# A change to a kernel

A Trainium2 kernel in raw Bass. Each change is traced through the code before it is run; then its result is given, and at the end why.

## The inputs

From the reference program:

~~~python
D_MODEL = 1024
BATCH = 1
SEQ = 256
DEPTH = 2
N_MIXERS = 2
HEAD_DIM = 64
N_HEADS = D_MODEL // HEAD_DIM
MIX_WIDTH = N_HEADS * HEAD_DIM
N_KV_A = max(1, N_HEADS // 8)
N_KV_B = max(1, N_HEADS // 4)
WINDOW = 128
MOBA_BLOCK = 256
MOBA_TOPK = 3
MOBA_Q_CHUNK = 16
ROPE_THETA = 10000.0
NORM_EPS = 1e-5
NEG = -1e30
N_LAYERS_A = (DEPTH + 1) // 2
N_LAYERS_B = DEPTH // 2
IN_A = 2 * MIX_WIDTH + 2 * N_KV_A * HEAD_DIM
IN_B = 2 * MIX_WIDTH + 2 * N_KV_B * HEAD_DIM
N_ATTN_HEADS = 8
N_KV_HEADS = 2
GQA_GROUP = N_ATTN_HEADS // N_KV_HEADS
ATTN_WIDTH = N_ATTN_HEADS * HEAD_DIM
KV_WIDTH = N_KV_HEADS * HEAD_DIM
ROPE_DIM = HEAD_DIM // 4
ROPE_THETA_2 = 500000.0
DILATED_PATTERNS = ((128, 1), (512, 4), (2048, 16))
ATTN_BLOCK = 128
SSM_HEAD_DIM = 64
SSM_HEADS = 16
SSM_INNER = SSM_HEADS * SSM_HEAD_DIM
SSM_GROUPS = 2
D_STATE = 128
CONV_WIDTH = 4
CHUNK = 128
CONV_CH = SSM_INNER + 2 * SSM_GROUPS * D_STATE
MIX_WIDTH_2 = ATTN_WIDTH + SSM_INNER
Q_END = ATTN_WIDTH
def setup_inputs(seed=0):
    out = dict(first_inputs(seed))
    for name, value in second_inputs(seed + 1).items():
        if name != "x":
            out[name + "_2"] = value
    return out
def setup_inputs(seed=0):
    import zlib
    import numpy as np
    out = dict(_drawn_inputs(seed))
    spreads = {}
    factors = {'norm_g': 4.859,
     'conv_b_2': 4.152,
     'ssm_norm_2': 2.849,
     'norm_ffn_2': 3.151,
     'final_norm_2': 2.86}
    for name, (base, spread) in spreads.items():
        noise = np.random.default_rng([zlib.crc32(name.encode()), seed]).standard_normal(out[name].shape)
        drawn = base * np.exp(spread * noise) if base else spread * noise
        out[name] = __import__('jax').numpy.asarray(drawn.astype(out[name].dtype))
    for name, factor in factors.items():
        out[name] = (out[name] * factor).astype(out[name].dtype)
    return out
~~~

## The kernel

This version passes the check below. Parts that the changes do not touch are left out, as marked.

~~~python
import math
from contextlib import ExitStack
import numpy as np
import concourse.bass as bass
from concourse import mybir
F32 = mybir.dt.float32
F32R = mybir.dt.float32r
BF16 = mybir.dt.bfloat16
I32 = mybir.dt.int32
ALU = mybir.AluOpType
ACT = mybir.ActivationFunctionType
AXX = mybir.AxisListType.X
S, D, P = 256, 1024, 128
M = S // P
KD = D // P
HD = 64
NEG = -1e30
EPS = 1e-5
SCALE = HD ** -0.5
FF = 2816
KF = FF // P
UPW = 256
NUP = FF // UPW
SSM = 1024
CONV = SSM + 512
NST = 128
SH = 16
NCT = CONV // P
RAW, SPLIT = 3, 3
SETUP_AT = 15
POOL_SPLITS = 6
POOL_BOTH = (2, 3)
AHEAD = 2
CH = 8 * 272
NSCR = 4
QC = 3 * P
C_ID, C_U, C_CT = 0, P, 2 * P
C_COS, C_SIN, C_INV = C_CT + QC, C_CT + QC + 2 * HD, C_CT + QC + 4 * HD
C_KEEP = C_INV + 8
C_MASK = C_KEEP
C_SEL = C_MASK + 3 * QC + P
C_ALL = C_SEL + 32
M_SCAN, M_SEL = 3 * QC, 3 * QC + P
# ... lines 44 to 81 left out
        self.kind, self.i = kind, i
        self.loads, self.outs, self.needs, self.size = loads, outs, needs, size
        self.first, self.last = first, last
        self.buf, self.before, self.src, self.dst, self.k0 = buf, before, src, dst, k0
        self.bank, self.banks, self.obank, self.block = bank, banks, obank, block
        self.m, self.n, self.u, self.g, self.j, self.t, self.q, self.mg = m, n, u, g, j, t, q, mg
        self.gain, self.added, self.of, self.what, self.rstd = gain, added, of, what, rstd
        self.att, self.head, self.pair, self.half, self.p, self.pv = att, head, pair, half, p, pv
        self.oev, self.den, self.es, self.z = oev, den, es, z
        self.nkv, self.dt, self.kind_of, self.ev, self.rope = nkv, dt, kind_of, ev, rope
        self.layer, self.conv, self.soft, self.sums = layer, conv, soft, sums
        self.xback, self.bback, self.state, self.decay = xback, bback, state, decay
class Bank:
    def __init__(self, at, before):
        self.at, self.before, self.freed = at, before, None
class Schedule:
    def __init__(self):
        self.steps, self.count, self.blocks, self.banks = [], {}, [], []
        self.parts, self.quarters, self.gains = 0, [], []
        self.soon, self.filled, self.added, self.turned, self.oturned = [], {}, {}, {}, {}
        self.pool_splits = []
        self.heads, self.loaded, self.mult_flips, self.plain_flips = 0, 0, 0, 0
    def step(self, kind, **of):
        s = Step(kind, self.count.get(kind, 0), **of)
        self.count[kind] = s.i + 1
        self.steps.append(s)
        return s
    def bank(self):
        n = len(self.banks)
        b = Bank(n % NSCR, self.banks[n - NSCR] if n >= NSCR else None)
        assert b.before is None or b.before.freed is not None, "a bank is taken before it is freed"
        self.banks.append(b)
        return b
    def block(self, width):
        g = len(self.blocks)
        b = {"pair": g % 2, "width": width, "before": self.blocks[g - 2] if g >= 2 else None,
             "evac": [None, None], "ready": [None, None]}
        self.blocks.append(b)
        return b
    def goes_on(self, work=()):
        if self.soon:
            self.soon.pop(0)()
        for f in work:
            f()
    def chunk(self, loads, outs, needs, first, last, beside=()):
        order = [(b, wd, ts, m) for b, wd, ts in outs for m in range(M)]
        s = self.step("chunk", loads=loads, outs=order, needs=needs, first=first, last=last,
                      size=sum(x[0] for x in loads))
        self.goes_on(beside)
        assert self.step("rest", of=s).i == s.i
        if last:
            for b, _, _, m in order[:-1]:
                self.parts += 1
                b["ready"][m] = ("part", self.parts)
            order[-1][0]["ready"][M - 1] = ("chunk_tensor", s.i + 1)
        return s
    def quarter(self, kind, **of):
        n = len(self.quarters)
        s = self.step(kind, buf=n % 2, before=self.quarters[n - 2] if n >= 2 else None, **of)
        self.quarters.append(None)
        return s
    def turn(self, src, dst, k0, m):
        b = self.bank()
        s = self.step("turn", src=src, dst=dst, k0=k0, m=m, bank=b)
        b.freed = (s, "vector")
        self.quarters[self.quarters.index(None)] = s
        return s
    def gain(self, src):
        if src is not None:
            self.loaded += 1
        g = {"src": src, "i": len(self.gains), "loaded": self.loaded, "users": [], "made": None}
        self.gains.append(g)
        return g
def attention(sc, n):
    a = sc.att
    if 2 <= n <= a["heads"] + 1:
        b = sc.bank()
        s = sc.step("flip", head=n - 2, att=a, bank=b, p=a["base"] + n - 2,
                    n=len(a["flip"]) + (sc.mult_flips if a["kind"] == "h" else sc.plain_flips))
        b.freed = (s, "vector" if a["kind"] == "h" else "scalar")
        a["flip"].append(s)
    if n < a["heads"]:
        b = sc.bank()
        s = sc.step("scores", head=n, att=a, bank=b, p=a["base"] + n)
        b.freed = (s, "scalar")
        a["scores"].append(s)
    if 3 <= n <= a["heads"] + 2:
        head = n - 3
        if head % 2 == 0:
            a["obank"] = sc.bank()
        s = sc.step("pv", head=head, att=a, bank=a["obank"], p=a["base"] + head)
        a["pv"].append(s)
        if head % 2 == 1:
            o = sc.step("oev", att=a, pair=head // 2, bank=a["obank"], pv=s)
            a["obank"].freed = (o, "scalar")
            a["oev"].append(o)
def add(sc, block, n, m):
    block["evac"][m] = sc.added[n, m] = sc.step("added", n=n, m=m, block=block)
def times_gain(sc, n, m):
    gain = sc.gain_now
    s = sc.quarter("gained", n=n, m=m, gain=gain, added=sc.added.get((n, m)))
    gain["users"].append(s)
    sc.filled[n, m] = s
def turn_x(sc, n, *ms):
    for m in ms or range(M):
        sc.turned[n, m] = sc.turn(sc.filled[n, m], "x", 4 * n, m)
def squares(sc, n):
    for m in range(M):
        sc.step("square", n=n, m=m, added=sc.added.get((n, m)))
def factor(sc, what):
    a = sc.step("meansq", what=what, of=sc.count["square"])
    sc.rstd = sc.step("newton", what=what, before=a)
def norm_goes_on(sc, mid):
    def second_half():
        turn_x(sc, 1, 0)
        squares(sc, 0)
        if mid:
            squares(sc, 1)
            factor(sc, "first")
    def factors():
        turn_x(sc, 1, 1)
        if mid:
            normed_residual(sc)
            squares(sc, 0)
            squares(sc, 1)
            factor(sc, "both")
        else:
            squares(sc, 1)
            factor(sc, "h")
    sc.soon += [second_half, factors]
def normed_residual(sc):
    for m in range(M):
        s = sc.step("final", m=m, rstd=sc.rstd)
        for n in range(2):
            sc.added[n, m] = s
def project_chunk(sc, w, cols, ks, block, first, last, beside=(), then=()):
    src = [(len(ks) * cw, (w, c0, cw, ks)) for c0, cw in cols]
    width = sum(cw for _, cw in cols)
    outs = [(block, width, [("x", k, i * width) for i, k in enumerate(ks)])]
    need = [[sc.turned[n, m] for n in range(2) if 4 * n in ks] for m in range(M)]
    sc.chunk(src, outs, need, first, last, beside)
    sc.goes_on(then)
def halves(sc, w, cols, a=(), b=(), c=()):
    blk = sc.block(sum(cw for _, cw in cols))
    project_chunk(sc, w, cols, [0, 1, 2, 3], blk, True, False, a, b)
    project_chunk(sc, w, cols, [4, 5, 6, 7], blk, False, True, c)
    return blk
def out_product(sc, w, kt, beside, mid=False):
    bs = [sc.block(512), sc.block(512)]
    c = 0
    for k0 in range(0, kt, 4):
        ks = list(range(k0, k0 + 4))
        end = k0 + 4 == kt
        for n in range(2):
            need = [[sc.oturned[k0 // 4, m]] for m in range(M)]
            def begin(n=n):
                if n == 0:
                    add(sc, bs[0], 0, 0)
                    times_gain(sc, 0, 0)
                else:
                    turn_x(sc, 0, 0)
                    add(sc, bs[1], 1, 0)
                    times_gain(sc, 1, 0)
            between, after = beside.get(c, ((), ()))
            if end:
                between = list(between) + [begin]
            sc.chunk([(4 * 512, (w, n * 512, 512, ks))],
                     [(bs[n], 512, [("o", k, i * 512) for i, k in enumerate(ks)])],
                     need, k0 == 0, end, between)
            sc.goes_on(after)
            c += 1
            if end:
                if n:
                    turn_x(sc, 0, 1)
                add(sc, bs[n], n, 1)
                times_gain(sc, n, 1)
    norm_goes_on(sc, mid)
def evacs(sc, b, kind, **of):
    for m in range(M):
        b["evac"][m] = sc.step(kind, m=m, block=b, rstd=sc.rstd, **of)
    return b["evac"][1]
def turn_keys(sc, a, kr):
    for t in range(a["nkv"] // 2):
        bk = sc.bank()
        s = sc.step("turn_k", t=t, rope=kr, bank=bk)
        bk.freed = (s, "scalar")
        a["tk"].append(s)
def turn_queries(sc, a, j, rq):
    for t in range(2):
        bk = sc.bank()
        s = sc.step("turn_q", j=j, t=t, rope=rq, bank=bk)
        bk.freed = (s, "scalar")
        a["tq"].append(s)
def fill_gates(sc, a, half, z):
    es = sc.step("sink", att=a, half=half) if a["kind"] == "a" else None
    den = sc.step("den", att=a, half=half, es=es, oev=a["oev"][4 * half + 3])
    a["gates"][half] = [sc.quarter("gate" if half and not m else "pool_gate", att=a, half=half, m=m, z=z, den=den) for m in range(M)]
def turn_gates(sc, a, half, *ms):
    for m in ms or range(M):
        sc.oturned[half, m] = sc.turn(a["gates"][half][m], "o", 4 * half, m)
def new_attention(sc, which, heads, nkv):
    if sc.heads:
        count_flips(sc)
    a = sc.att = {"kind": which, "heads": heads, "nkv": nkv, "scores": [], "flip": [], "pv": [], "oev": [],
                  "base": sc.heads, "tk": [], "tq": [], "gates": {}}
    sc.heads += heads
    return a
def count_flips(sc):
    if sc.att["kind"] == "h":
        sc.mult_flips += len(sc.att["flip"])
    else:
        sc.plain_flips += len(sc.att["flip"])
def mixer_ab(sc, which, w_in, w_out, nkv, mid=False):
    kvw = nkv * HD
    a = new_attention(sc, which, 16, nkv)
    def att(*ns):
        return [lambda n=n: attention(sc, n) for n in ns]
    kv = [(D, 2 * kvw)]
    b = halves(sc, w_in, [(0, 512)])
    ev = evacs(sc, b, "ev_q", j=0, kind_of=which)
    rq0 = sc.step("pool_rope" if nkv > 2 else "rope_q", j=0, kind_of=which, ev=ev)
    if nkv == 2:
        b = sc.block(2 * kvw)
        project_chunk(sc, w_in, kv, list(range(KD)), b, True, True)
    else:
        b = halves(sc, w_in, kv)
    ev = evacs(sc, b, "ev_kv", nkv=nkv, dt=None)
    kr = sc.step("rope_k", nkv=nkv, kind_of=which, ev=ev)
    if sc.heads == 16:
        bk = sc.bank()
        s = sc.step("taps", bank=bk)
        bk.freed = (s, "scalar")
    b = halves(sc, w_in, [(512, 512)], (), [lambda: turn_queries(sc, a, 0, rq0)], [lambda: turn_keys(sc, a, kr)])
    ev = evacs(sc, b, "ev_q", j=1, kind_of=which)
    rq1 = sc.step("pool_rope", j=1, kind_of=which, ev=ev)
    sc.goes_on(att(0))
    def queries():
        turn_queries(sc, a, 1, rq1)
        if mid:
            sc.step("mid_load", before=a["tq"][-1])
    b = halves(sc, w_in, [(D + 2 * kvw, 512)], att(1, 2), att(3, 4), [queries] + att(5, 6))
    za = evacs(sc, b, "ev_z", j=0, kind_of=which)
    sc.goes_on(att(7, 8))
    if mid:
        sc.gain_now = sc.gain(None)
        sc.gain_now["made"] = sc.step("mid_gain")
    b = halves(sc, w_in, [(D + 2 * kvw + 512, 512)], att(9, 10) + [lambda: fill_gates(sc, a, 0, za)], att(11, 12),
               att(13, 14))
    sc.goes_on([lambda: turn_gates(sc, a, 0)] + att(15, 16))
    zb = evacs(sc, b, "ev_z", j=1, kind_of=which)
    out_product(sc, w_out, KD, {
        0: (att(17), att(18) + [lambda: fill_gates(sc, a, 1, zb)]),
        1: ([lambda: turn_gates(sc, a, 1, 0)], [lambda: turn_gates(sc, a, 1, 1)])}, mid)
def hybrid(sc, layer, w, last_gain):
    a = new_attention(sc, "h", 8, 2)
    w_in, q0, kv0, z0, x0, dt0 = w["in"], 0, 512, 768, 1792, 3328
    scan = {}
    def att(*ns):
        return [lambda n=n: attention(sc, n) for n in ns]
    def conv(j, u):
        bk = sc.bank()
        s = sc.step("conv", j=j, u=u, bank=bk, ev=scan["ev", j], layer=layer,
                    conv=scan["silu", j - 1] if j else None)
        bk.freed = (s, "vector")
        scan["conv", j] = s
    def conv_silu(j):
        scan["silu", j] = sc.step("conv_silu", j=j, layer=layer, conv=scan["conv", j])
    def evac_x(b, j):
        scan["ev", j] = evacs(sc, b, "ev_x", j=j, conv=scan["conv", j - 1] if j else None)
    def back(j):
        b1, b2 = sc.bank(), sc.bank()
        s = sc.step("xback", j=j, banks=(b1, b2), conv=scan["silu", j + 1], sums=scan["sums"])
        b1.freed = b2.freed = (s, "scalar")
        scan["xback", j] = s
    def bback():
        b1, b2 = sc.bank(), sc.bank()
        s = sc.step("bback", banks=(b1, b2), conv=scan["silu", 0])
        b1.freed = b2.freed = (s, "scalar")
        scan["bback"] = s
    def sums():
        bk = sc.bank()
        scan["sums"] = sc.step("sums", bank=bk, before=scan["soft3"])
        bk.freed = (scan["sums"], "vector")
    def decay(g, m, i):
        bk = sc.bank()
        s = sc.step("decay", q=i, mg=(m, g), bank=bk, sums=scan["sums"], bback=scan["bback"])
        bk.freed = (s, "scalar")
        scan["decay", g, m, i] = s
    def state(g):
        bk = sc.bank()
        s = sc.step("state", g=g, bank=bk, xback=scan["xback", g], bback=scan["bback"])
        bk.freed = (s, "scalar")
        scan["state", g] = s
    def scanned(g, m):
        yb = sc.bank()
        for i in range(2):
            last = sc.step("diag", q=i, m=m, g=g, bank=yb, decay=scan["decay", g, m, i], xback=scan["xback", g])
        ob = None
        if m == 1:
            ob = sc.bank()
            last = sc.step("off", g=g, bank=ob, state=scan["state", g])
        y = sc.step("join", m=m, g=g, bank=yb, obank=ob, last=last, z=scan["z", g], xback=scan["xback", g])
        yb.freed = (y, "vector")
        if ob:
            ob.freed = (y, "vector")
    def group_norm(g):
        ra = sc.step("meansq", what="y", g=g, of=sc.count["join"])
        rb = sc.step("newton", what="y", g=g, before=ra)
        scan["y", g] = []
        for m in range(M):
            s = sc.quarter("ynorm", m=m, g=g, rstd=rb, gain=scan["gain"])
            scan["gain"]["users"].append(s)
            scan["y", g].append(s)
    def turn_y(g, *ms):
        for m in ms or range(M):
            sc.oturned[1 + g, m] = sc.turn(scan["y", g][m], "o", 4 + 4 * g, m)
    def do(f, *x):
        return [lambda: f(*x)]
    b = halves(sc, w_in, [(q0, 512)])
    ev = evacs(sc, b, "ev_q", j=0, kind_of="h")
    rq = sc.step("rope_q", j=0, kind_of="h", ev=ev)
    b = sc.block(272)
    project_chunk(sc, w_in, [(kv0, 256), (dt0, 16)], list(range(8)), b, True, True)
    ev = evacs(sc, b, "ev_kv", nkv=2, dt=layer)
    kr = sc.step("rope_k", nkv=2, kind_of="h", ev=ev)
    def soft(n):
        before = scan.get(f"soft{n - 1}")
        scan[f"soft{n}"] = sc.step(f"soft{n}", layer=layer, ev=ev, before=before)
    b = halves(sc, w_in, [(x0 + SSM, 512)], do(turn_queries, sc, a, 0, rq) + do(soft, 1),
               do(turn_keys, sc, a, kr) + do(soft, 2), att(0) + do(soft, 3))
    evac_x(b, 0)
    sc.goes_on(att(1))
    next_chunk = sc.count["chunk"]
    for i in range(POOL_SPLITS):
        if i in POOL_BOTH:
            sc.pool_splits.append((next_chunk + i, 0))
        sc.pool_splits.append((next_chunk + i, 1))
    b = halves(sc, w_in, [(x0, 512)], att(2) + do(sums), do(conv, 0, 0) + att(3), att(4) + do(conv, 0, 1))
    evac_x(b, 1)
    sc.goes_on(att(5))
    b = halves(sc, w_in, [(x0 + 512, 512)], do(conv_silu, 0) + att(6), do(conv, 1, 0) + att(7), att(8) + do(conv, 1, 1))
    evac_x(b, 2)
    sc.goes_on(att(9))
    scan["gain"] = sc.gain(("ssm_norm", layer))
    b = halves(sc, w_in, [(z0, 512)], do(conv_silu, 1) + att(10) + do(fill_gates, sc, a, 0, None), do(conv, 2, 0) + do(bback),
               do(back, 0) + do(conv, 2, 1))
    scan["z", 0] = evacs(sc, b, "ev_z", j=0, kind_of="h")
    sc.goes_on(do(conv_silu, 2) + do(turn_gates, sc, a, 0))
    b = halves(sc, w_in, [(z0 + 512, 512)], do(decay, 0, 0, 0) + do(decay, 0, 0, 1) + do(state, 0),
               do(back, 1) + do(scanned, 0, 0), do(decay, 0, 1, 0) + do(decay, 0, 1, 1))
    scan["z", 1] = evacs(sc, b, "ev_z", j=1, kind_of="h")
    sc.goes_on(do(scanned, 0, 1) + do(group_norm, 0))
    def next_gain():
        sc.gain_now = sc.gain(("norm_ffn", layer))
    out_product(sc, w["out"], 12, {
        0: (do(decay, 1, 0, 0) + do(state, 1), do(decay, 1, 0, 1)),
        1: (do(scanned, 1, 0) + do(turn_y, 0, 0), do(turn_y, 0, 1) + do(decay, 1, 1, 0) + do(decay, 1, 1, 1)),
        2: (do(scanned, 1, 1) + do(group_norm, 1) + do(next_gain), ()),
        3: (do(turn_y, 1, 0), do(turn_y, 1, 1))})
    pend = None
    hturn = []
    for u in range(NUP):
        b = sc.block(2 * UPW)
        for half in range(2):
            ks = list(range(4 * half, 4 * half + 4))
            sc.chunk([(4 * UPW, (w["gate"], u * UPW, UPW, ks)), (4 * UPW, (w["up"], u * UPW, UPW, ks))],
                     [(b, 2 * UPW, [("x", k, i * 2 * UPW) for i, k in enumerate(ks)])],
                     [[sc.turned[half, m]] for m in range(M)], half == 0, half == 1)
            sc.goes_on()
            if half == 0 and pend is not None:
                hturn.append(sc.turn(pend, "h", 2 * pend.u, 0))
                pend = None
        pend = sc.quarter("ev_up", u=u, block=b, rstd=sc.rstd)
        b["evac"] = [pend, pend]
    sc.gain_now = sc.gain(last_gain)
    b0, b1 = sc.block(512), sc.block(512)
    for j in range(KF // 2):
        if j == 1:
            hturn.append(sc.turn(pend, "h", 2 * pend.u, 0))
        def first_block_ends():
            for m in range(M):
                add(sc, b0, 0, m)
            for m in range(M):
                if layer == 0:
                    times_gain(sc, 0, m)
# ... lines 467 to 488 left out
    sc = Schedule()
    sc.gain_now = sc.gain(("norm_g", 0))
# ... lines 491 to 497 left out
    sc.gain_now = sc.gain(("norm_g", 1))
# ... lines 499 to 503 left out
def due(s):
    if s.kind == "begin":
        return [(0, 0), (0, 1)]
    if s.i < 2:
        return {("chunk", 0): [(1, 0), (1, 1)], ("rest", 0): [(2, 0)],
                ("chunk", 1): [(2, 1), (3, 0)], ("rest", 1): [(3, 1)]}[s.kind, s.i]
    return [(s.i + AHEAD, 0 if s.kind == "chunk" else 1)]
def half_of(c, half):
    return slice(half * c.size // 2, (half + 1) * c.size // 2)
PARTS = {
# ... lines 514 to 518 left out
    "scores": ("tensor", "vector", "scalar"), "flip": ("tensor", "scalar", "vector"), "pv": ("tensor",),
    "oev": ("scalar",), "sink": ("vector", "scalar"), "den": ("vector",), "gate": ("vector",), "pool_gate": ("gpsimd",), "pool_rope": ("gpsimd",),
    "soft1": ("vector", "scalar"), "soft2": ("vector", "scalar"), "soft3": ("vector",),
    "sums": ("tensor", "vector", "scalar"), "conv": ("tensor", "scalar", "vector"), "conv_silu": ("scalar",),
    "bback": ("tensor", "scalar"), "xback": ("tensor", "scalar", "gpsimd"), "state": ("tensor", "scalar"),
# ... lines 524 to 527 left out
def build(nc, t):
    def w3(ap):
        return ap.rearrange("(k p) n -> p k n", p=P)
# ... lines 531 to 533 left out
    sc = build_schedule(w)
# ... lines 535 to 538 left out
    def at(name, shape, dt, where=None):
        size = math.prod(shape[1:]) * (2 if dt == BF16 else 4)
        size = -(-size // 32) * 32
        if where is None:
            where = place[0]
            place[0] += size
        else:
            at.end = max(at.end, where + size)
        return nc.alloc_sbuf_tensor_at(name, shape, dt, offset=where), where + size
    def keep(name, shape, dt=F32):
        return at(name, shape, dt)[0]
# ... lines 550 to 559 left out
    masks = keep("masks", [P, 3 * QC + P + 32], BF16)
    csum = keep("csum", [P, P], BF16)
    identb = keep("identb", [P, P], BF16)
# ... lines 563 to 583 left out
    base = place[0]
# ... lines 585 to 598 left out
        def put(name, shape, dt=F32, where=None):
            x, e = at(f"{tag}_{name}", shape, dt, p[0] if where is None else where)
            b[name + "_at"] = (p[0] if where is None else where)
            if where is None:
                p[0] = e
            b[name] = x
            return e
        nkv, heads = (2, 8) if hybrid_ else (4, 16)
# ... lines 607 to 658 left out
    psum = [nc.alloc_psum_tensor(f"bank{i}", [P, 512], F32) for i in range(8)]
    sem = {}
    for kind, who in PARTS.items():
        for e in who:
            sem[kind, e] = nc.alloc_semaphore(f"{kind}_{e}")
    raw_in = [nc.alloc_semaphore(f"raw_in{i}") for i in range(RAW)]
    part_done = nc.alloc_semaphore("part_done")
    x_in = nc.alloc_semaphore("x_in")
    const_in = nc.alloc_semaphore("const_in")
    masks_in = nc.alloc_semaphore("masks_in")
    sinks_in = nc.alloc_semaphore("sinks_in")
    small_in = nc.alloc_semaphore("small_in")
    mid_in = nc.alloc_semaphore("mid_in")
    x_first = [nc.alloc_semaphore(f"x_first{m}") for m in range(M)]
    raw_first = nc.alloc_semaphore("raw_first")
    gain_in = nc.alloc_semaphore("gain_in")
    setup_dve = nc.alloc_semaphore("setup_vector")
    setup_act = nc.alloc_semaphore("setup_scalar")
    out_done = [nc.alloc_semaphore(f"out_done{m}") for m in range(M)]
    chain = {e: nc.alloc_semaphore(f"chain_{e}") for e in ("vector", "scalar", "gpsimd")}
    links = {"vector": 0, "scalar": 0, "gpsimd": 0}
    def ended(eng, step, who):
        eng.wait_ge(sem[step.kind, who], step.i + 1)
    def freed(eng, bank):
        if bank.before is not None:
            step, who = bank.before.freed
            if step.kind == "flip":
                eng.wait_ge(sem["flip", who], step.n + 1)
            else:
                ended(eng, step, who)
        return psum[4 + bank.at]
    def ready(eng, block, m):
        name, v = block["ready"][m]
        eng.wait_ge(part_done if name == "part" else sem["chunk", "tensor"], v)
        return psum[2 * block["pair"] + m]
    def link(eng, who, ins):
        links[who] += 1
        ins.then_inc(chain[who], 1)
        eng.wait_ge(chain[who], links[who])
    def split_done(eng, i, half):
        if (i, half) in sc.pool_splits:
            eng.wait_ge(sem["chunk", "gpsimd"], sc.pool_splits.index((i, half)) + 1)
        else:
            eng.wait_ge(sem["chunk", "vector"], 2 * i + half + 1 - sum(x < (i, half) for x in sc.pool_splits))
    def split_low(engine, c, half):
        r, cols = c.i % SPLIT, half_of(c, half)
        return engine.tensor_tensor(lo[r][:, cols], raw[c.i % RAW][:, cols], hi[r][:, cols].bitcast(F32),
                                    ALU.subtract)
    def norm_parts(s):
        if s.what == "y":
            g = slice(2 * s.g, 2 * s.g + 2)
            return rmy[:, 0, g], rmy[:, 1, g], rmy[:, 2, g], newt[:, 1 + s.g, :]
        return sumsq, rms[:, 0, :], rms[:, 2 if s.what == "first" else 1, :], newt[:, 0, :]
    def spread(ap, shape):
        return ap.broadcast_to(shape)
# ... lines 714 to 717 left out
    NSMALL = 6
# ... lines 719 to 763 left out
    def _(pe):
        def transpose(out, in_):
            return nc.tensor.transpose(out, in_, ident)
        pe.wait_ge(const_in, 16)
        for s in sc.steps:
# ... lines 769 to 808 left out
            elif s.kind == "turn_k":
                B = A if s.rope.kind_of != "h" else Hb
                ended(pe, s.rope, "vector")
                bank = freed(pe, s.bank)
                for g in range(2):
                    for m in range(M):
                        kd = B["kdup"][:, m, 2 * s.t + g, :, :].rearrange("p a d -> p (a d)")
                        last = transpose(bank[:, (2 * g + m) * P:(2 * g + m + 1) * P], kd)
                last.then_inc(sem["turn_k", "tensor"], 1)
            elif s.kind == "turn_q":
                B = A if s.rope.kind_of != "h" else Hb
                ended(pe, s.rope, PARTS[s.rope.kind][-1])
                bank = freed(pe, s.bank)
                for g in range(2):
                    for m in range(M):
                        c0 = s.j * 512 + (2 * s.t + g) * P
                        last = transpose(bank[:, (2 * g + m) * P:(2 * g + m + 1) * P], B["q"][:, m, c0:c0 + P])
                last.then_inc(sem["turn_q", "tensor"], 1)
            elif s.kind == "scores":
                a, hd = s.att, s.head
                B = Hb if a["kind"] == "h" else A
                kv = hd // (a["heads"] // a["nkv"])
                ended(pe, a["tk"][-1], "scalar")
                ended(pe, a["tq"][hd // 4], "scalar")
                bank = freed(pe, s.bank)
                mk = {"a": 0, "b": 1, "h": 2}[a["kind"]]
                nc.tensor.matmul(bank[:, 0:QC], identb[:, :], masks[:, mk * QC:(mk + 1) * QC], start=True, stop=False)
                r = 64 * (hd % 2)
                q, k = B["qT"], B["kT"]
                nc.tensor.matmul(bank[:, 0:P], q[r:r + 64, hd // 2, 0:P], k[r:r + 64, kv, 0:P], start=False, stop=False)
                nc.tensor.matmul(bank[:, P:QC], q[r:r + 64, hd // 2, P:S], k[r:r + 64, kv, 0:S],
                                 start=False, stop=True).then_inc(sem["scores", "tensor"], 1)
            elif s.kind == "flip":
                a = s.att
                B = Hb if a["kind"] == "h" else A
                ended(pe, a["scores"][s.head], "scalar")
                bank = freed(pe, s.bank)
                pr = B[f"prob{s.p % 2}"]
                for i in range(3):
                    last = transpose(bank[:, i * P:(i + 1) * P], pr[:, i * P:(i + 1) * P])
                last.then_inc(sem["flip", "tensor"], 1)
            elif s.kind == "pv":
                a, hd = s.att, s.head
                B = Hb if a["kind"] == "h" else A
                kv = hd // (a["heads"] // a["nkv"])
                pe.wait_ge(sem["flip", "vector" if a["kind"] == "h" else "scalar"], a["flip"][hd].n + 1)
                bank = freed(pe, s.bank) if hd % 2 == 0 else psum[4 + s.bank.at]
                pt, v = B[f"probT{s.p % 2}"], B["v1"]
                W1 = HD + 1
                c0 = (hd % 2) * 2 * W1
                nc.tensor.matmul(bank[:, c0:c0 + W1], pt[:, 0:P], v[:, 0, kv, :], start=True, stop=True)
                nc.tensor.matmul(bank[:, c0 + W1:c0 + 2 * W1], pt[:, P:2 * P], v[:, 0, kv, :], start=True, stop=False)
                nc.tensor.matmul(bank[:, c0 + W1:c0 + 2 * W1], pt[:, 2 * P:QC], v[:, 1, kv, :],
                                 start=False, stop=True).then_inc(sem["pv", "tensor"], 1)
            elif s.kind == "sums":
                ended(pe, s.before, "vector")
                bank = freed(pe, s.bank)
                da = Hb["da"][:, 0, :]
                nc.tensor.matmul(bank[:, 0:32], upper, da, start=True, stop=True)
                nc.tensor.matmul(bank[:, 32:64], ones[:, :], da, start=True, stop=True)
                nc.tensor.matmul(bank[0:96, 64:64 + P], Hb["da"][:, :, :].rearrange("p a s -> p (a s)"), upper,
                                 start=True, stop=True).then_inc(sem["sums", "tensor"], 1)
            elif s.kind == "conv":
                ended(pe, s.ev, "scalar")
                bank = freed(pe, s.bank)
                for i in range(2):
                    for m in range(M):
                        c0 = (2 * s.u + i) * P
                        last = transpose(bank[:, (2 * i + m) * P:(2 * i + m + 1) * P], Hb["xin"][:, m, c0:c0 + P])
                last.then_inc(sem["conv", "tensor"], 1)
            elif s.kind == "bback":
                ended(pe, s.conv, "scalar")
# ... lines 881 to 888 left out
                for g in range(2):
                    last = transpose(bank[:, g * P:(g + 1) * P], ct[:, 8 + g, 0:P])
                last.then_inc(sem["bback", "tensor"], 1)
            elif s.kind == "xback":
                ended(pe, s.conv, "scalar")
# ... lines 894 to 898 left out
            elif s.kind == "state":
# ... lines 900 to 902 left out
                nc.tensor.matmul(bank[:, :], Hb["bt"][:, s.g, :], Hb["xgd"][:, s.g * 512:(s.g + 1) * 512],
                                 start=True, stop=True).then_inc(sem["state", "tensor"], 1)
            elif s.kind == "decay":
                m, g = s.mg
# ... lines 907 to 925 left out
            elif s.kind == "off":
                ended(pe, s.state, "scalar")
                bank = freed(pe, s.bank)
                nc.tensor.matmul(bank[:, :], Hb["cT"][:, 10 + s.g, P:S], Hb["st"][:, s.g * 512:(s.g + 1) * 512],
                                 start=True, stop=True).then_inc(sem["off", "tensor"], 1)
    @blk.scalar
    def _(act):
        def split(c, half):
            if c.i == 0:
                act.wait_ge(raw_in[0] if half else raw_first, 16)
            elif half == 0:
                act.wait_ge(raw_in[c.i % RAW], arrived[c.i])
            if half == 0 and c.i >= SPLIT:
                act.wait_ge(sem["chunk", "tensor"], c.i - SPLIT + 1)
            cols = half_of(c, half)
            nc.scalar.activation(hi[c.i % SPLIT][:, cols], raw[c.i % RAW][:, cols], ACT.Copy)\
              .then_inc(sem["chunk", "scalar"], 1)
        def done(ins, s):
            ins.then_inc(sem[s.kind, "scalar"], 1)
        def load_small():
            act.dma_start(sinks[:, 0, :], t["sinks_a"][0].partition_broadcast(P)).then_inc(sinks_in, 16)
            with nc.allow_non_contiguous_dma("a column of positions"):
                act.dma_start(posi[:, :], t["positions_2"][0].rearrange("(m p) -> p m", p=P)).then_inc(small_in, 16)
            for n, name in enumerate(("dt_bias_2", "a_log_2", "d_skip_2")):
                act.dma_start(small[:, :, n, :], t[name].partition_broadcast(P)).then_inc(small_in, 16)
            act.dma_start(stage[:, :], t["cst"][:, C_KEEP:C_ALL]).then_inc(masks_in, 16)
            act.dma_start(taps_in[0:8 * NCT, :], t["conv_w_2"].rearrange("l t (c p) -> (l t c) p", p=P))\
               .then_inc(small_in, 16)
            act.dma_start(taps_in[8 * NCT:10 * NCT, :], t["conv_b_2"].rearrange("l (c p) -> (l c) p", p=P))\
               .then_inc(small_in, 16)
        junked = []
        def square_sum(x, out, s):
            if junked:
                ended(act, junked[-1], "scalar")
            done(nc.scalar.activation(junk[:, :], x, ACT.Square, accum_out=out), s)
            junked.append(s)
        for s in sc.steps:
# ... lines 963 to 990 left out
            elif s.kind == "ev_kv":
                ended(act, s.rstd, "vector")
                bank = ready(act, s.block, s.m)
                B = Hb if s.dt is not None else A
# ... lines 995 to 1003 left out
            elif s.kind == "ev_q":
# ... lines 1005 to 1008 left out
                B = Hb if s.kind_of == "h" else A
                done(nc.scalar.activation(B["q"][:, s.m, s.j * 512:(s.j + 1) * 512], bank[:, :], ACT.Copy,
                                          scale=rms[:, 1, s.m:s.m + 1]), s)
            elif s.kind == "ev_z":
                bank = ready(act, s.block, s.m)
                B = Hb if s.kind_of == "h" else A
# ... lines 1015 to 1043 left out
            elif s.kind == "turn_k":
                B = A if s.rope.kind_of != "h" else Hb
# ... lines 1046 to 1048 left out
            elif s.kind == "turn_q":
                B = A if s.rope.kind_of != "h" else Hb
# ... lines 1051 to 1054 left out
            elif s.kind == "scores":
                a, hd = s.att, s.head
                B = Hb if a["kind"] == "h" else A
                act.wait_ge(sem["scores", "vector"], s.i + 1)
                if s.i >= 2:
                    act.wait_ge(sem["flip", "tensor"], s.i - 1)
                bank, pr = psum[4 + s.bank.at], B[f"prob{s.p % 2}"]
                nc.scalar.activation(pr[:, 0:P], bank[:, 0:P], ACT.Exp, scale=SCALE, bias=shift[:, hd, 0:1])
                done(nc.scalar.activation(pr[:, P:QC], bank[:, P:QC], ACT.Exp, scale=SCALE,
                                          bias=shift[:, hd, 1:2]), s)
            elif s.kind == "flip" and s.att["kind"] != "h":
                act.wait_ge(sem["flip", "tensor"], s.i + 1)
                if s.i >= 2:
                    act.wait_ge(sem["pv", "tensor"], s.i - 1)
                done(nc.scalar.activation(A[f"probT{s.p % 2}"][:, :], psum[4 + s.bank.at][:, 0:QC], ACT.Copy), s)
            elif s.kind == "oev":
                a = s.att
                B = Hb if a["kind"] == "h" else A
# ... lines 1073 to 1086 left out
            elif s.kind == "sums":
                act.wait_ge(sem["sums", "vector"], s.i + 1)
                nc.scalar.activation(Hb["dec"][:, :], Hb["dif"][:, :], ACT.Exp)
                done(nc.scalar.activation(Hb["ecs"][:, :], Hb["ncs"][:, 1, :], ACT.Exp, scale=-1.0), s)
            elif s.kind == "conv":
                if s.i == 0:
                    act.wait_ge(sem["taps", "scalar"], 1)
                act.wait_ge(sem["conv", "tensor"], s.i + 1)
                if s.conv is not None:
                    ended(act, s.conv, "scalar")
# ... lines 1097 to 1108 left out
            elif s.kind == "bback":
                act.wait_ge(sem["bback", "tensor"], s.i + 1)
                nc.scalar.activation(Hb["cb"][:, :, :, :].rearrange("p m g l -> p (m g l)"),
                                     psum[4 + s.banks[0].at][:, :], ACT.Copy)
# ... lines 1113 to 1138 left out
    def _(pool):
        def row(name, layer):
            whole = {"final": t["final_norm_2"], "final_g": t["final_g"]}
            return (whole[name] if name in whole else gain_rows[name][layer]).partition_broadcast(P)
        def load_gain(g):
            if g["i"]:
                ended(pool, sc.gains[g["i"] - 1]["users"][-1], "vector")
            pool.dma_start(gains[:, :], row(*g["src"])).then_inc(gain_in, 16)
# ... lines 1147 to 1150 left out
        after = {id(sc.gains[g["i"] - 1]["users"][-1]): g for g in sc.gains[1:] if g["src"] is not None}
        for s in sc.steps:
# ... lines 1153 to 1184 left out
            if s.kind == "pool_gate":
                B = Hb if s.att["kind"] == "h" else A
# ... lines 1187 to 1215 left out
    def _(dve):
        tt, ts, stt = nc.vector.tensor_tensor, nc.vector.tensor_scalar, nc.vector.scalar_tensor_tensor
        def chained(ins):
            link(dve, "vector", ins)
        def split(c, half):
            dve.wait_ge(sem["chunk", "scalar"], 2 * c.i + half + 1)
            split_low(nc.vector, c, half).then_inc(sem["chunk", "vector"], 1)
        def done(ins, s):
            ins.then_inc(sem[s.kind, "vector"], 1)
        def rope(x, cos, sin, t1, t2, half):
            tt(t1, x, cos, ALU.mult)
            tt(t2[..., 0:half], x[..., half:2 * half], sin[..., 0:half], ALU.mult)
            chained(tt(t2[..., half:2 * half], x[..., 0:half], sin[..., half:2 * half], ALU.mult))
            return tt(x, t1, t2, ALU.add)
# ... lines 1230 to 1245 left out
        def set_up():
            dve.wait_ge(masks_in, 16)
            dve.wait_ge(sinks_in, 16)
            nc.vector.memset(ones[:, :], 1.0)
            ts(sinks[:, 1, :], sinks[:, 0, :], -1.0, None, ALU.mult)
            nc.vector.tensor_copy(identb[:, :], ident)
            chained(nc.vector.tensor_copy(masks[:, :], stage[:, :]))
# ... lines 1253 to 1272 left out
        def tables():
            dve.wait_ge(setup_act, 2)
            for f, sign in enumerate((1.0, -1.0)):
                ts(trig[:, :, f, 0:8], sine[:, :, f, :], sign, None, ALU.mult)
                ts(trig[:, :, f, 8:16], sine[:, :, f, :], 1.0, None, ALU.mult)
            chained(ts(small[:, :, 1, :], small[:, :, 1, :], -1.0, None, ALU.mult))
        for s in sc.steps:
# ... lines 1280 to 1318 left out
            elif s.kind == "meansq":
                sq, ms, _, _ = norm_parts(s)
                if s.what == "y":
                    dve.wait_ge(sem["join", "scalar"], s.of)
                    done(ts(ms, sq, 1.0 / 512, EPS, ALU.mult, ALU.add), s)
                else:
                    dve.wait_ge(sem["square", "scalar"], s.of)
                    q = sumsq[:, :].rearrange("p (m n) -> p m n", n=2)
                    chained(tt(ms, q[:, :, 0], q[:, :, 1], ALU.add))
# ... lines 1328 to 1351 left out
            elif s.kind == "rope_k":
                B = Hb if s.kind_of == "h" else A
# ... lines 1354 to 1362 left out
            elif s.kind == "rope_q":
                B = Hb if s.kind_of == "h" else A
# ... lines 1365 to 1374 left out
            elif s.kind == "scores":
                a, hd = s.att, s.head
                dve.wait_ge(sem["scores", "tensor"], s.i + 1)
                rm = rowmax[:, s.i % 2, :]
                nc.vector.tensor_reduce(rm[:, 0:1], psum[4 + s.bank.at][:, 0:P], AXX, ALU.max)
# ... lines 1380 to 1384 left out
            elif s.kind == "flip" and s.att["kind"] == "h":
                dve.wait_ge(sem["flip", "tensor"], s.i + 1)
                if s.i >= 2:
                    dve.wait_ge(sem["pv", "tensor"], s.i - 1)
                done(tt(Hb[f"probT{s.p % 2}"][:, :], psum[4 + s.bank.at][:, 0:QC], mult, ALU.mult), s)
            elif s.kind == "sink":
                dve.wait_ge(sem["scores", "vector"], s.att["scores"][8 * s.half + 7].i + 1)
                e = slice(8 * s.half, 8 * s.half + 8)
                done(tt(esink[:, e, :], shift[:, e, :], spread(sinks[:, 0, e].unsqueeze(2), [P, 8, M]), ALU.add), s)
            elif s.kind == "den":
                B = Hb if s.att["kind"] == "h" else A
# ... lines 1396 to 1403 left out
            elif s.kind == "gate":
                B = Hb if s.att["kind"] == "h" else A
# ... lines 1406 to 1444 left out
            elif s.kind == "sums":
                dve.wait_ge(sem["sums", "tensor"], s.i + 1)
                bank = psum[4 + s.bank.at]
                chained(ts(Hb["ncs"][:, :, :].rearrange("p m s -> p (m s)"), bank[:, 0:32], -1.0, None, ALU.mult))
# ... lines 1449 to 1456 left out
            elif s.kind == "conv":
                dve.wait_ge(sem["conv", "scalar"], s.i + 1)
                cw, bank = convw[:, s.layer, :, :], psum[4 + s.bank.at]
                for tap in range(1, 4):
# ... lines 1461 to 1518 left out
_INS = ["x", "norm_g", "w_in_a", "sinks_a", "w_in_b", "w_out", "positions_2", "norm_mix_2", "w_in_2", "conv_w_2",
        "conv_b_2", "dt_bias_2", "a_log_2", "d_skip_2", "ssm_norm_2", "w_out_2", "norm_ffn_2", "w_gate_2",
        "w_up_2", "w_down_2", "final_norm_2", "final_g"]
def kernel(**inputs):
# ... lines 1523 to 1526 left out
    for name in _INS:
        a = np.ascontiguousarray(inputs[name])
        arrays[f"in_{name}"] = a
        t[name] = nc.dram_tensor(f"in_{name}", a.shape, mybir.dt.from_np(a.dtype), kind="ExternalInput").ap()
    c = constants()
    arrays["in_cst"] = c
    t["cst"] = nc.dram_tensor("in_cst", c.shape, F32, kind="ExternalInput").ap()
    t["out"] = nc.dram_tensor("out", (1, S, D), F32, kind="ExternalOutput").ap()
# ... lines 1535 to 1538 left out
~~~

## The check

Each version is built for the chip and then run in the instruction-level simulator with its race detector on. The run must end, and the outputs must be finite and agree with the reference within bounds. A version can fail by a data race, a semaphore race, a deadlock, NaN or inf, wrong values, a read of memory that it has not written, or a refusal by the build. The simulator fills memory that was never written with NaN and refuses most reads of bytes that still belong to an earlier tile.

## Change 1, to the kernel above

~~~diff
--- before.py
+++ after.py
@@ -154,27 +154,30 @@
         return g
 def attention(sc, n):
     a = sc.att
-    if 2 <= n <= a["heads"] + 1:
-        b = sc.bank()
-        s = sc.step("flip", head=n - 2, att=a, bank=b, p=a["base"] + n - 2,
-                    n=len(a["flip"]) + (sc.mult_flips if a["kind"] == "h" else sc.plain_flips))
-        b.freed = (s, "vector" if a["kind"] == "h" else "scalar")
-        a["flip"].append(s)
-    if n < a["heads"]:
-        b = sc.bank()
-        s = sc.step("scores", head=n, att=a, bank=b, p=a["base"] + n)
-        b.freed = (s, "scalar")
-        a["scores"].append(s)
-    if 3 <= n <= a["heads"] + 2:
-        head = n - 3
-        if head % 2 == 0:
-            a["obank"] = sc.bank()
-        s = sc.step("pv", head=head, att=a, bank=a["obank"], p=a["base"] + head)
-        a["pv"].append(s)
-        if head % 2 == 1:
-            o = sc.step("oev", att=a, pair=head // 2, bank=a["obank"], pv=s)
-            a["obank"].freed = (o, "scalar")
-            a["oev"].append(o)
+    pairs = a["heads"] // 2
+    if 1 <= n <= pairs:
+        for head in (2 * n - 2, 2 * n - 1):
+            b = sc.bank()
+            s = sc.step("flip", head=head, att=a, bank=b, p=a["base"] + head,
+                        n=len(a["flip"]) + (sc.mult_flips if a["kind"] == "h" else sc.plain_flips))
+            b.freed = (s, "vector" if a["kind"] == "h" else "scalar")
+            a["flip"].append(s)
+    if n < pairs:
+        b0, b1 = sc.bank(), sc.bank()
+        s0 = sc.step("scores", head=2 * n, att=a, bank=b0, p=a["base"] + 2 * n)
+        s1 = sc.step("scores", head=2 * n + 1, att=a, bank=b1, p=a["base"] + 2 * n + 1, of=s0)
+        s0.pair = s1
+        for b, s in ((b0, s0), (b1, s1)):
+            b.freed = (s, "scalar")
+            a["scores"].append(s)
+    if 2 <= n <= pairs + 1:
+        a["obank"] = sc.bank()
+        for head in (2 * n - 4, 2 * n - 3):
+            s = sc.step("pv", head=head, att=a, bank=a["obank"], p=a["base"] + head)
+            a["pv"].append(s)
+        o = sc.step("oev", att=a, pair=head // 2, bank=a["obank"], pv=s)
+        a["obank"].freed = (o, "scalar")
+        a["oev"].append(o)
 def add(sc, block, n, m):
     block["evac"][m] = sc.added[n, m] = sc.step("added", n=n, m=m, block=block)
 def times_gain(sc, n, m):
@@ -319,18 +322,18 @@
         turn_queries(sc, a, 1, rq1)
         if mid:
             sc.step("mid_load", before=a["tq"][-1])
-    b = halves(sc, w_in, [(D + 2 * kvw, 512)], att(1, 2), att(3, 4), [queries] + att(5, 6))
+    b = halves(sc, w_in, [(D + 2 * kvw, 512)], att(1), att(2), [queries] + att(3))
     za = evacs(sc, b, "ev_z", j=0, kind_of=which)
-    sc.goes_on(att(7, 8))
+    sc.goes_on(att(4))
     if mid:
         sc.gain_now = sc.gain(None)
         sc.gain_now["made"] = sc.step("mid_gain")
-    b = halves(sc, w_in, [(D + 2 * kvw + 512, 512)], att(9, 10) + [lambda: fill_gates(sc, a, 0, za)], att(11, 12),
-               att(13, 14))
-    sc.goes_on([lambda: turn_gates(sc, a, 0)] + att(15, 16))
+    b = halves(sc, w_in, [(D + 2 * kvw + 512, 512)], att(5) + [lambda: fill_gates(sc, a, 0, za)], att(6),
+               att(7))
+    sc.goes_on([lambda: turn_gates(sc, a, 0)] + att(8))
     zb = evacs(sc, b, "ev_z", j=1, kind_of=which)
     out_product(sc, w_out, KD, {
-        0: (att(17), att(18) + [lambda: fill_gates(sc, a, 1, zb)]),
+        0: (att(9), [lambda: fill_gates(sc, a, 1, zb)]),
         1: ([lambda: turn_gates(sc, a, 1, 0)], [lambda: turn_gates(sc, a, 1, 1)])}, mid)
 def hybrid(sc, layer, w, last_gain):
     a = new_attention(sc, "h", 8, 2)
@@ -410,20 +413,17 @@
     b = halves(sc, w_in, [(x0 + SSM, 512)], do(turn_queries, sc, a, 0, rq) + do(soft, 1),
                do(turn_keys, sc, a, kr) + do(soft, 2), att(0) + do(soft, 3))
     evac_x(b, 0)
-    sc.goes_on(att(1))
     next_chunk = sc.count["chunk"]
     for i in range(POOL_SPLITS):
         if i in POOL_BOTH:
             sc.pool_splits.append((next_chunk + i, 0))
         sc.pool_splits.append((next_chunk + i, 1))
-    b = halves(sc, w_in, [(x0, 512)], att(2) + do(sums), do(conv, 0, 0) + att(3), att(4) + do(conv, 0, 1))
+    b = halves(sc, w_in, [(x0, 512)], att(1) + do(sums), do(conv, 0, 0), att(2) + do(conv, 0, 1))
     evac_x(b, 1)
-    sc.goes_on(att(5))
-    b = halves(sc, w_in, [(x0 + 512, 512)], do(conv_silu, 0) + att(6), do(conv, 1, 0) + att(7), att(8) + do(conv, 1, 1))
+    b = halves(sc, w_in, [(x0 + 512, 512)], do(conv_silu, 0) + att(3), do(conv, 1, 0), att(4) + do(conv, 1, 1))
     evac_x(b, 2)
-    sc.goes_on(att(9))
     scan["gain"] = sc.gain(("ssm_norm", layer))
-    b = halves(sc, w_in, [(z0, 512)], do(conv_silu, 1) + att(10) + do(fill_gates, sc, a, 0, None), do(conv, 2, 0) + do(bback),
+    b = halves(sc, w_in, [(z0, 512)], do(conv_silu, 1) + att(5) + do(fill_gates, sc, a, 0, None), do(conv, 2, 0) + do(bback),
                do(back, 0) + do(conv, 2, 1))
     scan["z", 0] = evacs(sc, b, "ev_z", j=0, kind_of="h")
     sc.goes_on(do(conv_silu, 2) + do(turn_gates, sc, a, 0))
@@ -825,19 +825,26 @@
                         last = transpose(bank[:, (2 * g + m) * P:(2 * g + m + 1) * P], B["q"][:, m, c0:c0 + P])
                 last.then_inc(sem["turn_q", "tensor"], 1)
             elif s.kind == "scores":
+                if s.of is not None:
+                    continue
                 a, hd = s.att, s.head
                 B = Hb if a["kind"] == "h" else A
                 kv = hd // (a["heads"] // a["nkv"])
                 ended(pe, a["tk"][-1], "scalar")
                 ended(pe, a["tq"][hd // 4], "scalar")
                 bank = freed(pe, s.bank)
+                both = (bank, freed(pe, s.pair.bank))
                 mk = {"a": 0, "b": 1, "h": 2}[a["kind"]]
-                nc.tensor.matmul(bank[:, 0:QC], identb[:, :], masks[:, mk * QC:(mk + 1) * QC], start=True, stop=False)
-                r = 64 * (hd % 2)
+                for bank in both:
+                    nc.tensor.matmul(bank[:, 0:QC], identb[:, :], masks[:, mk * QC:(mk + 1) * QC],
+                                     start=True, stop=False)
                 q, k = B["qT"], B["kT"]
-                nc.tensor.matmul(bank[:, 0:P], q[r:r + 64, hd // 2, 0:P], k[r:r + 64, kv, 0:P], start=False, stop=False)
-                nc.tensor.matmul(bank[:, P:QC], q[r:r + 64, hd // 2, P:S], k[r:r + 64, kv, 0:S],
-                                 start=False, stop=True).then_inc(sem["scores", "tensor"], 1)
+                for r, bank in zip((0, 64), both):
+                    nc.tensor.matmul(bank[:, 0:P], q[r:r + 64, hd // 2, 0:P], k[r:r + 64, kv, 0:P],
+                                     start=False, stop=False)
+                for r, bank in zip((0, 64), both):
+                    nc.tensor.matmul(bank[:, P:QC], q[r:r + 64, hd // 2, P:S], k[r:r + 64, kv, 0:S],
+                                     start=False, stop=True).then_inc(sem["scores", "tensor"], 1)
             elif s.kind == "flip":
                 a = s.att
                 B = Hb if a["kind"] == "h" else A
~~~

### Trace

1. The diff, hunk by hunk.
   - `attention`: a call now covers two heads. It takes banks for two flips, two scores and one `obank`, then makes two `pv` steps and one `oev`. It touches scratch banks `psum[4..7]`, the flip/scores/pv/oev counters, `prob0/1` and `probT0/1`.
   - `mixer_ab`: calls `att(0)` to `att(9)` replace `att(0)` to `att(18)`; the places of `fill_gates` and `turn_gates` stay.
   - `hybrid`: calls `att(0)` to `att(5)` replace `att(0)` to `att(10)`; two `goes_on` calls go.
   - PE `scores`: the second step of a pair is skipped, and the first issues six matmuls into two banks, with row halves 0 and 64 alternating.

2. Range of the calls. With 16 heads, `pairs` = 8. Scores run at n=0..7, flips at n=1..8 and pv at n=2..9, so `att(0..9)` covers all heads. With 8 heads, `pairs` = 4 and the last pv is at n=5. `fill_gates` reads `a["oev"][4 * half + 3]`. `oev[3]` is appended at n=5 and `oev[7]` at n=9, and both precede their `fill_gates`. `sink` needs `scores[7]`, made at n=3, and `scores[15]`, made at n=7. Every index exists.

3. Queries and keys. At n=3 the heads are 6 and 7, needing `tq[1]`; at n=4 heads 8 and 9 need `tq[2]`. `[queries] + att(3)` turns j=1 before n=4. A pair shares `hd // 4`, `hd // 2` and `kv`, because group sizes are 8, 4 and 4. One wait on the even head serves both.

4. PE scores. Do the alternating row tiles write one bank? `zip((0, 64), both)` gives row half 0 one bank and row half 64 the other, so each row tile has its own PSUM bank. That satisfies the Trainium skill's PSUM rule against different row tiles entering one bank together. Each bank's mask matmul has `start=True` and later ones `start=False`, so the two groups clear only their own bank's bits. The two final matmuls each increment `sem["scores", "tensor"]`, in order s0 then s1. The Trainium skill on TensorE states that matmuls complete in program order, so the readers' `s.i + 1` matches. Defaults of `of` and `pair` in `Step.__init__` are on left-out lines; the passing code relies on other unset fields.

5. Scores on ScalarE. `prob{s.p % 2}` is rewritten by head i after `act.wait_ge(sem["flip", "tensor"], s.i - 1)`. For head 2 that is flip count 1, meaning head 0. In call n=1, PE issues flips 0 and 1 before scores 2 and 3, so this wait can be met. For head 15 it is count 14, met by flip 13, issued in n=7 before scores 14 and 15. No cycle here.

6. Bank numbers. Let call n=0 take k and k+1, and count only attention's banks where they are consecutive inside a call.
   - n=1 takes f0, f1, s0, s1.
   - n=2 takes five in a row: f0 = b, f1 = b+1, s0 = b+2, s1 = b+3, o = b+4.
   - `bank()` sets `before` to the bank four earlier, so o's `before` is b, the flip of head 2 in the same call.

   Nothing can fall between: `attention` is one function with no `goes_on` inside. `b.freed` for the flip is set at once, so the assertion in `bank()` holds and the schedule is produced.

7. Can pv of head 0 wait on the flip of head 2 safely? In the PE stream of n=2 the order is flip 2, flip 3, scores pair (4, 5), pv 0, pv 1. For pv 0, `hd % 2 == 0`, so `bank = freed(pe, s.bank)`. In `freed`, the step kind is `flip`, giving `eng.wait_ge(sem["flip", who], step.n + 1)`. In the first attention of kind other than "h", n = 2, so PE waits for flip/scalar to reach 3. That increment comes from ScalarE's copy of head 2 into `probT0`.

8. What does that ScalarE copy wait for? Its lines: `act.wait_ge(sem["flip", "tensor"], s.i + 1)` and, for `s.i >= 2`, `act.wait_ge(sem["pv", "tensor"], s.i - 1)`. With s.i = 2 the second wait is pv/tensor >= 1. The only first increment of that semaphore is by the last matmul of pv 0: `.then_inc(sem["pv", "tensor"], 1)`. PE issues it only after step 7's wait. So pv 0 needs flip/scalar = 3, and flip/scalar = 3 needs pv 0. ScalarE's queue is in order, so it cannot skip on; PE cannot pass its wait either.

9. Was the old order free of this? There call n made flip n-2 and pv n-3. The copy of head n-2 waited on pv n-4, which came in the preceding call, so PE had issued it already. The wait is now two heads back in the same call, and the pv sits behind the bank of that very flip.

10. Does a middle or hybrid trip differ? At n=5, flips are heads 8 and 9 and pv heads are 6 and 7; the copy of head 8 waits on pv count 7, i.e. head 6, whose `obank` waits on flip 8's bank. Same loop. In hybrid the copier is VectorE with the same two waits. At n=8 no scores are taken, so o's `before` is a bank taken ahead of this call, by `turn_gates`; that trip would be clear, but it is never reached.

11. Could anything fail earlier? Calls n=0 and n=1 have flips 0 and 1 only, with `s.i < 2`, so no pv wait applies. The new operands are the same slices as before, and the bank handover waits in `freed` are kept for both score banks. The left-out tail of the VectorE scores step is not judged.

12. Weighing. The circular wait at n=2 of the first attention holds on every schedule: PE at pv 0 for flip/scalar 3, ScalarE at flip 2 for pv/tensor 1. No race or wrong value seen in the printed lines precedes it. The forecast is that the run stops in deadlock.

Verdict before the run: it deadlocks (chance of passing: 3 in 100).

### Result

The version deadlocked.

~~~text
DeadlockException: Deadlock detected!
simulate(): machine quiescent with 43 timeline(s) still parked — deadlock:
  core 0 I-192: parked on SemWait { wait: SyncWait { sync_type: semaphore, id: 102, ant_name: Some("chunk_vector"), wait_mode: sem_ge_imm, wait_value: Some(17), wait_reg: None }, receive_overhead_ns: 0 }
  core 0 I-6179: parked on SemWait { wait: SyncWait { sync_type: semaphore, id: 134, ant_name: Some("pv_tensor"), wait_mode: sem_ge_imm, wait_value: Some(1), wait_reg: None }, receive_overhead_ns: 8 }
  core 0 I-7737: parked on SemWait { wait: SyncWait { sync_type: semaphore, id: 138, ant_name: Some("den_vector"), wait_mode: sem_ge_imm, wait_value: Some(1), wait_reg: None }, receive_overhead_ns: 35 }
  core 0 I-8057: parked on SemWait { wait: SyncWait { sync_type: semaphore, id: 101, ant_name: Some("chunk_scalar"), wait_mode: sem_ge_imm, wait_value: Some(17), wait_reg: None }, receive_overhead_ns: 7 }
[cut]
~~~

## Trying a fix

Steps 7 and 8 found it. I-6179, parked on `pv_tensor` >= 1, matches ScalarE's copy of head 2; the chunk and `den_vector` waits likely follow. The printed output is cut. Moving pv and oev ahead of the flips and scores breaks the loop; moving `obank` alone would block `s1`.

~~~diff
--- before.py
+++ after.py
@@ -156,4 +156,12 @@
     a = sc.att
     pairs = a["heads"] // 2
+    if 2 <= n <= pairs + 1:
+        a["obank"] = sc.bank()
+        for head in (2 * n - 4, 2 * n - 3):
+            s = sc.step("pv", head=head, att=a, bank=a["obank"], p=a["base"] + head)
+            a["pv"].append(s)
+        o = sc.step("oev", att=a, pair=head // 2, bank=a["obank"], pv=s)
+        a["obank"].freed = (o, "scalar")
+        a["oev"].append(o)
     if 1 <= n <= pairs:
         for head in (2 * n - 2, 2 * n - 1):
@@ -171,12 +179,4 @@
             b.freed = (s, "scalar")
             a["scores"].append(s)
-    if 2 <= n <= pairs + 1:
-        a["obank"] = sc.bank()
-        for head in (2 * n - 4, 2 * n - 3):
-            s = sc.step("pv", head=head, att=a, bank=a["obank"], p=a["base"] + head)
-            a["pv"].append(s)
-        o = sc.step("oev", att=a, pair=head // 2, bank=a["obank"], pv=s)
-        a["obank"].freed = (o, "scalar")
-        a["oev"].append(o)
 def add(sc, block, n, m):
     block["evac"][m] = sc.added[n, m] = sc.step("added", n=n, m=m, block=block)
~~~

Each pv now needs only flips copied in the preceding call, and its bank's earlier user is an earlier step. The fifth bank of a call, `s1`'s, follows `obank`, whose oev is already scheduled, so the assertion and PE's wait can be met. Copies of heads 2n-2 and 2n-1 find their pv counts already issued. Left-out oev waits and a race hidden by the deadlock remain risks; the printed waits favour a pass. Chance of passing: 85 in 100.

The patched version passed the check.

The pass confirms that the moved order ends the deadlock with no race or wrong value reported; the patched version was not run on a chip. The patch cures the fault and keeps the pairing. It gives up the place of flips and scores ahead of `pv` on PE. With `obank` alone moved to the head of the call, `b1`'s predecessor would have `freed` at None, so the assertion in `bank()` would stop the build.

## Why change 1 failed

The code's own waits decide: in in-order queues, the step that frees a reused bank must not wait for a step queued behind that reuse. Before the change, the `pv` that a flip's copy needed had been issued in the preceding call. On a chip (not run) the same waits would hang: the Trainium skill's page "PSUM — Partial Sum Buffer" makes ScalarE's queue strict FIFO, and matmuls start in program order.

The trace in hindsight. The forecast of a deadlock was right. Steps 6 to 8 decided it and hold. The message confirms the ScalarE side, value 1 included; the tensor side rests on the code.

One count in step 1 is false: in `hybrid` three `goes_on` calls go, those with `att(1)`, `att(5)` and `att(9)`, not two; no later step rests on it. Step 4 leaned on left-out defaults in `Step.__init__`; the run got past the build, so they did not stop it. The paired row tiles of step 4 stand unchanged in the patched version.

To carry over. When steps that share a rotating set of banks are regrouped, count the banks taken inside one call against the set's size (five against `NSCR` = 4 here), and check that the step freeing the reused bank does not itself wait on a step issued behind that reuse.
